# A change to a kernel

A Trainium2 kernel in Tile. Each change is traced through the code before it is run; then its result is given, and at the end why.

## The inputs

From the reference program:

~~~python
D_MODEL = 1024
BATCH = 1
SEQ = 512
DEPTH = 1
CTX_LEN = 256
GRID_W = 64
D_CONV = D_MODEL
CONV_WIDTH = 3
GLA_HEADS = 4
GLA_DK = D_MODEL // (2 * GLA_HEADS)
GLA_DV = D_MODEL // GLA_HEADS
GLA_RANK = 16
GLA_TAU = 16.0
GLA_CHUNK = 64
QK_DIM = GLA_HEADS * GLA_DK
V_DIM = GLA_HEADS * GLA_DV
D_FF = 4 * D_MODEL
N_MOD = 6
RMS_EPS = 1e-6
IN_SPLITS = (D_CONV, D_CONV, D_CONV, QK_DIM, QK_DIM, V_DIM, V_DIM, GLA_RANK, GLA_RANK, D_MODEL, D_MODEL)
N_IN = sum(IN_SPLITS)
kernel_name = "hybrid_shortconv_gla_prefix_dit_block"
_drawn_inputs = setup_inputs
def setup_inputs(seed: int = 0) -> dict:
    key = jax.random.key(seed)
    ks = jax.random.split(key, 24)
    nrm = jax.random.normal
    f32 = jnp.float32
    d = D_MODEL
    return {
        "x": nrm(ks[0], (BATCH, SEQ, d), f32),
        "c": nrm(ks[1], (BATCH, d), f32),
        "ctx": nrm(ks[2], (BATCH, CTX_LEN, d), f32),
        "c_ctx": nrm(ks[3], (d,), f32),
        "w_ada": nrm(ks[4], (DEPTH, d, N_MOD * d), f32) * (0.5 * d ** -0.5),
        "b_ada": nrm(ks[5], (DEPTH, N_MOD * d), f32) * 0.01,
        "g_norm1": 1.0 + 0.01 * nrm(ks[6], (DEPTH, d), f32),
        "w_in": nrm(ks[7], (DEPTH, d, N_IN), f32) * d ** -0.5,
        "b_in": nrm(ks[8], (DEPTH, N_IN), f32) * 0.01,
        "conv_w": nrm(ks[9], (DEPTH, CONV_WIDTH, D_CONV), f32) * CONV_WIDTH ** -0.5,
        "w_conv_out": nrm(ks[10], (DEPTH, D_CONV, d), f32) * D_CONV ** -0.5,
        "w_a2_f": nrm(ks[11], (DEPTH, GLA_RANK, QK_DIM), f32) * GLA_RANK ** -0.5,
        "b_a_f": 1.0 + 0.1 * nrm(ks[12], (DEPTH, QK_DIM), f32),
        "w_a2_b": nrm(ks[13], (DEPTH, GLA_RANK, QK_DIM), f32) * GLA_RANK ** -0.5,
        "b_a_b": 1.0 + 0.1 * nrm(ks[14], (DEPTH, QK_DIM), f32),
        "g_gla_norm": 1.0 + 0.01 * nrm(ks[15], (DEPTH, V_DIM), f32),
        "w_gla_out": nrm(ks[16], (DEPTH, V_DIM, d), f32) * V_DIM ** -0.5,
        "w_o": nrm(ks[17], (DEPTH, d, d), f32) * d ** -0.5,
        "g_norm2": 1.0 + 0.01 * nrm(ks[18], (DEPTH, d), f32),
        "w_up": nrm(ks[19], (DEPTH, d, D_FF), f32) * d ** -0.5,
        "w_down": nrm(ks[20], (DEPTH, D_FF, d), f32) * D_FF ** -0.5,
        "g_final": 1.0 + 0.01 * nrm(ks[21], (d,), f32),
    }
def setup_inputs(seed=0):
    import zlib
    import numpy as np
    out = dict(_drawn_inputs(seed))
    spreads = {}
    factors = {'ctx': 17.419,
     'c_ctx': 25.816,
     'b_ada': 3.232,
     'g_norm1': 21.391,
     'b_in': 23.159,
     'w_a2_f': 5.052,
     'b_a_f': 200.0,
     'w_a2_b': 3.294,
     'b_a_b': 179.631,
     'g_gla_norm': 200.0,
     'g_norm2': 200.0,
     'g_final': 158.323}
    for name, (base, spread) in spreads.items():
        noise = np.random.default_rng([zlib.crc32(name.encode()), seed]).standard_normal(out[name].shape)
        drawn = base * np.exp(spread * noise) if base else spread * noise
        out[name] = __import__('jax').numpy.asarray(drawn.astype(out[name].dtype))
    for name, factor in factors.items():
        out[name] = (out[name] * factor).astype(out[name].dtype)
    return out
~~~

## The kernel

This version passes the check below. Parts that the changes do not touch are left out, as marked.

~~~python
from contextlib import ExitStack
import concourse.bass as bass
import concourse.tile as tile
from concourse import mybir
from concourse._compat import with_exitstack
from concourse.masks import make_identity
F32 = mybir.dt.float32
F32R = mybir.dt.float32r
BF16 = mybir.dt.bfloat16
I32 = mybir.dt.int32
AF = mybir.ActivationFunctionType
ALU = mybir.AluOpType
P = 128
HP = P // 2
D = 1024
SEQ = 512
CTX = 256
KT = D // P
MT = SEQ // P
MC = CTX // P
HEADS = 4
DK = 128
DV = 256
RANK = 16
TAU = 16.0
EPS = 1e-6
GRID_W = 64
D_FF = 4 * D
NFF = D_FF // P
LEVELS = 7
C_XA, C_B, C_C, C_Q, C_K, C_V, C_R = 0, 1024, 2048, 3072, 3584, 4096, 5120
# ... lines 32 to 39 stand in the diff
    es: ExitStack,
    tc: tile.TileContext,
    x, c, ctx, c_ctx, w_ada, b_ada, g_norm1, w_in, b_in, conv_w, w_conv_out,
    w_a2_f, b_a_f, w_a2_b, b_a_b, g_gla_norm, w_gla_out, w_o, g_norm2,
    w_up, w_down, g_final, out,
):
    nc = tc.nc
    x, ctx, w_ada, w_in = x[0], ctx[0], w_ada[0], w_in[0]
    conv_w, w_conv_out, w_gla_out, w_o = conv_w[0], w_conv_out[0], w_gla_out[0], w_o[0]
# ... lines 49 to 57 stand in the diff
            self.engine = engine
        def __getattr__(self, name):
            op = getattr(self.engine, name)
            def traced(*args, **kwargs):
                ins = op(*args, **kwargs)
                if Engine.ordered:
                    tc.keep_in_program_order(ins)
                return ins
            return traced
# ... lines 67 to 74 stand in the diff
    def raw_tile(name):
        return wp.tile([P, 1024], F32, tag="raw", name=name, bufs=NRAW)
    def pinned(ins):
        tc.keep_in_program_order(ins)
    def split(src, hi, lo):
        act.copy(out=hi, in_=src)
        dve.tensor_tensor(out=lo, in0=src, in1=hi.bitcast(F32), op=ALU.subtract)
    def parts_of(name, src):
        got = blk(name + "h", F32R), blk(name + "l", F32R)
        split(src, *got)
        return got
    def weights(name, src):
        raw = raw_tile("r_" + name)
        a, b = src.shape[1], src.shape[2]
        nc.sync.dma_start(out=raw.rearrange("p (a b) -> p a b", a=a), in_=src)
        hi = wp.tile([P, 1024], F32R, tag="hi", name="h_" + name)
# ... lines 91 to 96 stand in the diff
            pe.matmul(ps, l, r, start=False, stop=stop and r is (rl if late else rh))
    def cols(w, c0, n=P):
        return w[:, c0:c0 + n].rearrange("(k p) c -> p k c", p=P)
    def rows(w, k0, c0):
        return w[k0 * P:(k0 + 2) * P, c0:c0 + 512].rearrange("(k p) c -> p k c", p=P)
    def rstd(name, ss, n):
        w = ss.shape[1]
        v = sp.tile([P, w], F32, tag="rs_v", name="v_" + name)
        y = sp.tile([P, w], F32, tag="rs_y", name="y_" + name)
        t = sp.tile([P, w], F32, tag="rs_t", name="t_" + name)
        dve.tensor_scalar(out=v, in0=ss, scalar1=1.0 / n, scalar2=EPS, op0=ALU.mult, op1=ALU.add)
# ... lines 108 to 111 left out
        dve.tensor_scalar(out=t, in0=t, scalar1=-0.5, scalar2=1.5, op0=ALU.mult, op1=ALU.add)
        dve.tensor_tensor(out=y, in0=y, in1=t, op=ALU.mult)
        return y
    def rstd_col(name, first, last, n):
        b, v, y, t = (sp.tile([P, 1], F32, tag="rc_" + i, name=f"{i}_{name}") for i in "bvyt")
        dve.tensor_scalar(out=b, in0=first, scalar1=1.0 / n, scalar2=EPS, op0=ALU.mult, op1=ALU.add)
        act.activation(out=t, in_=last, func=AF.Ln, scale=1.0 / n, bias=b)
        act.activation(out=y, in_=t, func=AF.Exp, scale=-0.5)
        dve.scalar_tensor_tensor(out=v, in0=last, scalar=1.0 / n, in1=b, op0=ALU.mult, op1=ALU.add)
        dve.scalar_tensor_tensor(out=t, in0=y, scalar=y, in1=v, op0=ALU.mult, op1=ALU.mult)
        dve.tensor_scalar(out=t, in0=t, scalar1=-0.5, scalar2=1.5, op0=ALU.mult, op1=ALU.add)
        return y, t
# ... lines 124 to 131 stand in the diff
    def ada_raw(k, q):
        raw = raw_tile(f"wa_{k}_{q}")
        for g in range(2):
            c0 = g * D + k * P
            nc.sync.dma_start(out=raw.rearrange("p (k g m) -> p k g m", k=KT // 2, g=2)[:, :, g, :],
                              in_=w_ada[q * 512:(q + 1) * 512, c0:c0 + P].rearrange("(k p) c -> p k c", p=P))
        return raw
    wa_first = [ada_raw(0, 0)]
    x_tok = []
    for m in range(MT):
        t = (blk(f"x_{m}_0"), blk(f"x_{m}_1"))
        for hf in range(2):
# ... lines 144 to 150 stand in the diff
        return wr
# ... lines 152 to 165 stand in the diff
    vec(nc.gpsimd, vec_a, 16, b_ada)
    vec(nc.gpsimd, vec_a, 64, g_norm1[0])
    vec(nc.gpsimd, vec_a, 72, g_norm2[0])
    vec(nc.gpsimd, vec_a, 80, g_gla_norm[0])
    vec(nc.gpsimd, vec_b, 0, b_in[0:C_LRF])
    vec(nc.gpsimd, vec_b, 48, b_in[C_GA:])
    nc.gpsimd.dma_start(out=vec_b[64:88, :], in_=conv_w.rearrange("t (r q) -> (t r) q", q=P))
    vec(nc.gpsimd, vec_b, 88, b_a_f[0])
    vec(nc.gpsimd, vec_b, 92, b_a_b[0])
    for s, (c0, w) in enumerate(((C_LRF, w_a2_f), (C_LRB, w_a2_b))):
        for i in range(3):
            r0 = 64 * s + 16 * i
            nc.gpsimd.dma_start(out=vec_b[96:97, r0:r0 + 16], in_=b_in[c0:c0 + RANK].unsqueeze(0))
            nc.gpsimd.dma_start(out=a2[r0:r0 + 16, :], in_=w[0])
    nc.sync.dma_start(out=lr_raw, in_=cols(w_in, C_LRF, 2 * RANK))
    col_a = const.tile([P, 88], F32, name="col_a")
    col_b = const.tile([P, 97], F32, name="col_b")
    def ca(i):
        return col_a[:, i:i + 1]
# ... lines 185 to 191 stand in the diff
            dve.scalar_tensor_tensor(out=junk, in0=src, scalar=1.0, in1=src, op0=ALU.mult, op1=ALU.mult, accum_out=dst)
    def scaled(eng, dst, src, scale):
        if eng is act:
            return act.activation(out=dst, in_=src, func=AF.Copy, scale=scale)
        else:
            return dve.tensor_scalar(out=dst, in0=src, scalar1=scale, scalar2=None, op0=ALU.mult)
    def token_sums(toks, ss, m):
        for hf in range(2):
            sum_sq(ss[:, m, hf:hf + 1], toks[m][hf], (act, dve)[hf])
    def token_rstd(name, ss):
        tot = sp.tile([P, ss.shape[1]], F32, tag="rs_s", name="s_" + name)
        dve.tensor_tensor(out=tot, in0=ss[:, :, 0], in1=ss[:, :, 1], op=ALU.add)
        return rstd(name, tot, D)
    def normalized(toks, r, hf, c0=0, c1=512):
# ... lines 206 to 216 left out
    def low_rank_parts(ps, n):
        parts = blk("lrp")[:, 0:n]
        act.copy(out=parts, in_=ps)
        return parts
    def low_rank_sum(parts, n):
        ps = psum("ps_lrs")[:, 0:n]
        pe.matmul(ps, lr_sel, parts, start=True, stop=True)
        return ps
    def constants():
        ps = psum("ps_vb")
        pe.transpose(out=ps[:, 0:97], in_=vec_b, identity=ident[:97, :97])
        dve.tensor_copy(out=col_b, in_=ps[:, 0:97])
        a2h, a2l = blk("a2h", F32R), blk("a2l")
        act.copy(out=a2h, in_=a2)
# ... lines 231 to 238 stand in the diff
    m_01 = const.tile([P, 1], F32, name="m_01")
    m_1, m_2 = row_m[:, 1:2], row_m[:, 2:3]
    a2s = blk("a2s", F32R)
    mod = const.tile([P, KT, 2, 2], F32, name="mod")
    c_hi, c_lo, c_f32, h_f32, wk = [], [], [], [], []
    _, h_hi = big("hh")
    _, h_lo = big("hl")
    def key_weights(k):
        wr = key_raws.pop(k)
        wk.append((blk(f"wkh_{k}", F32R), blk(f"wkl_{k}", F32R)))
        split(wr, *wk[k])
    def mod_products(k):
        psm = psum("ps_mod")
        for kk in range(KT):
            g = slice(32 * (kk % 4), 32 * (kk % 4) + 32)
            w = mod_w[k][kk // 4].rearrange("p (k n) -> p k n", k=KT // 2)
            pe.matmul(psm[g, 0:256], silu_w[:, kk, :], w[:, kk % 4, :], start=kk < 4, stop=kk >= 4)
# ... lines 256 to 262 stand in the diff
        psm = psum("ps_mc")
        for g in range(2):
            pe.matmul(psm[:, 2 * g:2 * g + 2], sm[:, g * P:(g + 1) * P], sel[:, 0:2], start=True, stop=True)
        dve.tensor_scalar(out=mod[:, k, 0, :], in0=psm[:, 0:2], scalar1=ca(16 + k), scalar2=None, op0=ALU.add)
        dve.tensor_scalar(out=mod[:, k, 1, :], in0=psm[:, 2:4], scalar1=ca(24 + k), scalar2=ca(64 + k), op0=ALU.add, op1=ALU.mult)
    def transposed(name, toks, k):
        pst = psum(name)
# ... lines 270 to 272 left out
    def latent_h(k, pst=None):
        pst = pst or transposed("ps_xt", x_tok, k)
        h_f32.append(blk("h_f32"))
        modulated(pst, h_hi[k], h_lo[k], h_f32[k], mod[:, k, 1, 0:1], mod[:, k, 0, 0:1])
    Engine.ordered = True
    dve.tensor_scalar(out=par, in0=par, scalar1=HP - 1, scalar2=None, op0=ALU.bitwise_and)
    dve.tensor_tensor(out=lev, in0=lev, in1=par, op=ALU.bitwise_xor)
    for l in range(LEVELS - 1):
        dve.tensor_scalar(out=masks[:, l, :], in0=lev, scalar1=1 << l, scalar2=None, op0=ALU.is_ge)
    for l in range(LEVELS - 2):
        dve.tensor_tensor(out=masks[:, l, :], in0=masks[:, l, :], in1=masks[:, l + 1, :], op=ALU.subtract)
    dve.tensor_tensor(out=ident2, in0=ident[:, 0:HP], in1=ident[:, HP:P], op=ALU.add)
    dve.tensor_scalar(out=ident2, in0=ident2, scalar1=2.0, scalar2=None, op0=ALU.mult)
    act.copy(out=ones_r, in_=ones)
    tmp_g = const.tile([P, 2, 4], F32, name="tmp_g")
    dve.tensor_reduce(out=tmp_g, in_=ident.rearrange("p (s g r) -> p s g r", s=2, g=4), axis=mybir.AxisListType.X, op=ALU.add)
    dve.tensor_tensor(out=row_m, in0=tmp_g[:, 0, 0:3], in1=tmp_g[:, 1, 0:3], op=ALU.add)
    dve.tensor_tensor(out=m_02, in0=row_m[:, 0:1], in1=row_m[:, 2:3], op=ALU.add)
# ... lines 291 to 297 stand in the diff
                        in_=sel[:, 16 * s:16 * s + 16].unsqueeze(1).to_broadcast([P, 3, RANK]))
    ps = psum("ps_c")
    pe.transpose(out=ps[:, 0:16], in_=vec_a[0:16, :], identity=ident[:16, :16])
    silu_c = const.tile([P, KT, 2], F32, name="silu_c")
    act.activation(out=silu_c, in_=ps[:, 0:16].rearrange("p (s k) -> p k s", s=2), func=AF.Silu)
    dve.tensor_copy(out=silu_w[:, :, 0:2], in_=silu_c)
    mod_w = {0: wa_first}
    pinned(nc.scalar.preload_act_table_set(TABLES))
    ss_x = const.tile([P, MT, 2], F32, name="ss_x")
    for m in range(MT):
        token_sums(x_tok, ss_x, m)
        if m == 2:
            ps = psum("ps_va")
# ... lines 311 to 316 left out
    sm = mod_rows(0, psm)
# ... lines 318 to 333 left out
    for k in range(KT):
# ... lines 335 to 351 left out
        for h in range(HEADS):
            if h == 0 and k + 1 < KT:
                sm = mod_rows(k + 1)
            if h == 2 and k + 1 < KT:
                with tc.high_priority(offset=60):
                    mod_cols(k + 1, sm)
                    latent_h(k + 1)
            mm3(ps_k[h], wk[k][0][:, h * P:(h + 1) * P], wk[k][1][:, h * P:(h + 1) * P], h_hi[k], h_lo[k], st, sp_, st)
        mm3(ps_q0, wq[0][:, k, :], wq[1][:, k, :], h_hi[k], h_lo[k], st, sp_)
    class Stream:
        def __init__(self, plan, ahead):
            self.plan, self.ahead = plan, ahead
            self.done, self.used, self.live, self.ready = 0, 0, 0, {}
# ... lines 365 to 371 stand in the diff
            self.used += 1
            self.pump()
            got, w = self.ready.pop(self.used - 1)
            assert got == name, (got, name)
            return w
        def free(self):
            self.live -= 1
            self.pump()
    plan = [("v", rows(w_in, 2 * g, C_V + 512 * hf)) for hf in range(2) for g in range(KT // 2)]
    plan.append(("q", cols(w_in, C_Q + DK)))
    for j in range(KT):
        plan += [("xa", cols(w_in, C_XA + j * P)), ("c", cols(w_in, C_C + j * P)), ("b", cols(w_in, C_B + j * P))]
        if j in (1, 4):
            plan.append(("q", cols(w_in, C_Q + (2 if j == 1 else 3) * DK)))
# ... lines 386 to 393 stand in the diff
        act.activation(out=hi, in_=ps, func=AF.Identity, bias=cb(96))
        dve.tensor_scalar(out=full, in0=ps, scalar1=cb(96), scalar2=None, op0=ALU.add)
        dve.tensor_tensor(out=full, in0=full, in1=hi.bitcast(F32), op=ALU.subtract)
        dve.tensor_scalar(out=full, in0=full, scalar1=m_1, scalar2=None, op0=ALU.mult)
        dve.scalar_tensor_tensor(out=st, in0=hi.bitcast(F32), scalar=m_02, in1=full, op0=ALU.mult, op1=ALU.add)
        return st
    def log_decay(name, st, h, s, dst):
        n = dst.shape[1]
        ps = psum("ps_g" + name)[:, 0:n]
# ... lines 403 to 412 left out
    v_ctx = [[None, None] for _ in range(MC)]
    lr_lat = low_rank("l", low_rank_sum(lr_parts, SEQ), SEQ)
    q_t[0] = blk("q_0")
    dve.tensor_scalar(out=q_t[0], in0=ps_q0, scalar1=cb(24), scalar2=float(DK) ** -0.5, op0=ALU.add, op1=ALU.mult)
    for h in range(HEADS):
        k_lat.append(blk(f"k_{h}"))
        act.activation(out=k_lat[h], in_=ps_k[h], func=AF.Identity, bias=cb(28 + h))
    ss_c = const.tile([P, MC, 2], F32, name="ss_c")
    for m in range(MC):
        token_sums(c_tok, ss_c, m)
    r_c = token_rstd("c", ss_c)
    for hf in range(2):
        normalized(c_tok, r_c, hf)
# ... lines 426 to 433 stand in the diff
        s0[h] = blk(f"s0_{h}")
        ls = [blk("cls")[:, 0:CTX] for _ in range(2)]
        w = [blk("cw")[:, 0:CTX] for _ in range(2)]
        for s in range(2):
            log_decay("c", lr_ctx[0], h, s, ls[s])
        dve.memset(w[0][:, CTX - 1:CTX], 0.0)
        dve.memset(w[1][:, 0:1], 0.0)
        yield
        dve.tensor_tensor_scan(out=w[0][:, 0:CTX - 1][:, ::-1], data0=ls[0][:, 1:CTX][:, ::-1],
                                     data1=zero[:, 0:CTX - 1], initial=0.0, op0=ALU.add, op1=ALU.add)
        dve.tensor_tensor_scan(out=w[1][:, 1:CTX], data0=ls[1][:, 0:CTX - 1],
                                     data1=zero[:, 0:CTX - 1], initial=0.0, op0=ALU.add, op1=ALU.add)
# ... lines 446 to 449 left out
        ps = psum("ps_kwt")
# ... lines 451 to 457 left out
        ps = psum("ps_s0")
# ... lines 459 to 462 left out
        act.copy(out=s0[h], in_=ps)
    def scores(name, k, q, off):
        ps = psum(name)[:, 0:MT * HP].rearrange("p (c t) -> p c t", c=MT)
# ... lines 466 to 470 left out
    def values_of(name, vt, h):
        got = []
        for m in range(len(vt)):
            if m % 2 == 0:
                hi, lo = blk(name + "h", F32R), blk(name + "l", F32R)
            ms = slice((m % 2) * DV, (m % 2 + 1) * DV)
# ... lines 477 to 481 left out
    def attention(h):
# ... lines 483 to 497 left out
        ps = scores("ps_sd", kk, q, 0)
# ... lines 499 to 554 left out
        for _ in cst:
# ... lines 556 to 563 left out
        for i in range(MT - 1):
            prev, sb = sb, blk("st")
            ps = psum("ps_st")
            for s in range(2):
                m = orders[s][i]
                cs = slice(s * DV, (s + 1) * DV)
# ... lines 570 to 580 left out
        for m in (1, 2, 0, 3):
            ps = psum("ps_o")[:, 0:DV]
            ms = slice(m * P, (m + 1) * P)
            mm3(ps, *(t[:, ms] for t in sc_p), *vl[m], True, False)
            mm3(ps, *(t[:, ms] for t in lpf_p), *st_p[0][m], False, False)
            mm3(ps, *(t[:, ms] for t in lrb_p), *st_p[1][m], False, True)
            dve.tensor_copy(out=v_of(o_tok, m, h), in_=ps)
            sum_sq(ss[:, m:m + 1], ps, act)
# ... lines 589 to 591 left out
        r = rstd("o", ss, DV)
        for m in range(MT):
            scaled(act, v_of(o_tok, m, h), v_of(o_tok, m, h), r[:, m:m + 1])
        heads_done.append(h)
# ... lines 596 to 602 stand in the diff
            nc.gpsimd.memset(acc[hf], 0.0)
            nc.gpsimd.dma_start(out=acc[hf][0:1, :], in_=b_ada[c0:c0 + 512].unsqueeze(0))
        for k in range(KT):
            wa = raw_tile("wa")
            nc.sync.dma_start(out=wa, in_=w_ada[k * P:(k + 1) * P, i * D:(i + 1) * D])
            for hf in range(2):
                dve.scalar_tensor_tensor(out=acc[hf], in0=wa[:, hf * 512:(hf + 1) * 512], scalar=silu_c[:, k, 0:1],
                                               in1=acc[hf], op0=ALU.mult, op1=ALU.add)
            yield
# ... lines 612 to 618 stand in the diff
        for hf in range(2):
            ps = psum("ps_ar")
            pe.matmul(ps, ones_r, parts[hf][0], start=True, stop=False)
            pe.matmul(ps, ones_r, parts[hf][1], start=False, stop=True)
            act.copy(out=acc[hf], in_=ps)
# ... lines 624 to 627 left out
    sh2 = const.tile([P, KT], F32, name="sh2")
    def second_mods():
        yield from ada_sum(3)
        ps = psum("ps_ac")
# ... lines 632 to 636 left out
        for hf in range(2):
# ... lines 638 to 641 left out
    def tiles(name, act, wt):
        ps = psum("ps_" + name)
        for k in range(KT):
            mm3(ps, wt[0][:, k, :], wt[1][:, k, :], act[k][0], act[k][1], k == 0, k == KT - 1)
        return ps
    h_lat = list(zip(h_hi, h_lo))
    def project(name, act=None):
        wt = ws.take(name)
        ps = tiles(name, act or h_lat, wt)
        ws.free()
        return ps
    def context_h():
        for k in range(KT):
            pst = transposed("ps_ct", c_tok, k)
            if k % 2 == 0:
                bh, bl, bf = blk(f"ch_{k}", F32R), blk(f"cl_{k}", F32R), blk("c_f32")
            o = CTX * (k % 2)
            c_hi.append(bh[:, o:o + CTX])
            c_lo.append(bl[:, o:o + CTX])
            c_f32.append(bf[:, o:o + CTX])
            modulated(pst[:, 0:CTX], c_hi[k], c_lo[k], c_f32[k], mod[:, k, 1, 1:2], mod[:, k, 0, 1:2])
    ya, gate, gb, og = [], [], [], []
    def projections():
        for hf in range(2):
            vb = blk(f"vb_{hf}")
            nc.gpsimd.dma_start(out=vb, in_=b_in[C_V + 512 * hf:C_V + 512 * hf + 512].partition_broadcast(P))
            wv = [ws.take("v") for _ in range(KT // 2)]
            for m in range(MT + MC):
                if hf == 0 and m == 2:
                    context_h()
                if hf == 0 and m == MT:
                    ps = psum("ps_lrc")[:, 0:CTX]
# ... lines 674 to 676 left out
                    for h in range(HEADS):
# ... lines 678 to 680 left out
                        if h % 2 == 0:
                            kb = blk(f"kc_{h}")
                        k_ctx.append(kb[:, CTX * (h % 2):CTX * (h % 2) + CTX])
                        act.activation(out=k_ctx[h], in_=ps, func=AF.Identity, bias=cb(28 + h))
                        if h == 0:
                            lr_ctx.append(low_rank("c", low_rank_sum(lr_parts_c, CTX), CTX))
                        if h % 2 == 0:
                            yield
                ps = psum("ps_v")
                for k in range(KT):
                    hh, hl = (h_hi[k], h_lo[k]) if m < MT else (c_hi[k], c_lo[k])
                    ms = slice((m % MT) * P, (m % MT + 1) * P)
                    mm3(ps, hh[:, ms], hl[:, ms], wv[k // 2][0][:, k % 2, :], wv[k // 2][1][:, k % 2, :], k == 0, k == KT - 1)
                    if m == MT + MC - 1 and k % 2:
                        ws.free()
                vt = blk(f"v_{m}_{hf}")
                dve.tensor_tensor(out=vt, in0=ps, in1=vb, op=ALU.add)
                (v_lat if m < MT else v_ctx)[m % MT][hf] = vt
                yield
        def query(h):
            ps = project("q")
            q_t[h] = blk(f"q_{h}")
            dve.tensor_scalar(out=q_t[h], in0=ps, scalar1=cb(24 + h), scalar2=float(DK) ** -0.5, op0=ALU.add, op1=ALU.mult)
        query(1)
        yield
        for j in range(KT):
            xa = blk("xa")
            ps = project("xa")
            act.activation(out=xa, in_=ps, func=AF.Identity, bias=cb(j))
            yield
            ps = project("c")
            dve.scalar_tensor_tensor(out=xa, in0=ps, scalar=cb(16 + j), in1=xa, op0=ALU.add, op1=ALU.mult)
            t = blk("cv")
            act.activation(out=t, in_=xa, func=AF.Copy, scale=cb(64 + 8 + j))
            u3 = xa.rearrange("p (r w) -> p r w", w=GRID_W)
            t3 = t.rearrange("p (r w) -> p r w", w=GRID_W)
            dve.scalar_tensor_tensor(out=t3[:, :, 1:], in0=u3[:, :, :-1], scalar=cb(64 + j), in1=t3[:, :, 1:], op0=ALU.mult, op1=ALU.add)
            dve.scalar_tensor_tensor(out=t3[:, :, :-1], in0=u3[:, :, 1:], scalar=cb(80 + j), in1=t3[:, :, :-1], op0=ALU.mult, op1=ALU.add)
            yield
            ps = project("b")
            dve.scalar_tensor_tensor(out=t, in0=ps, scalar=cb(8 + j), in1=t, op0=ALU.add, op1=ALU.mult)
            ya.append((blk(f"yah_{j}", F32R), blk(f"yal_{j}", F32R)))
            split(t, *ya[j])
            yield
            if j in (1, 4):
                query(2 if j == 1 else 3)
# ... lines 727 to 733 stand in the diff
            pinned(act.activation(out=gate[j], in_=gate[j], func=AF.Sigmoid))
        pinned(nc.scalar.preload_act_table_set(TABLES))
        for j in range(KT):
            ps = project("co", ya)
            dve.tensor_tensor(out=gate[j], in0=gate[j], in1=ps, op=ALU.mult)
            yield
    def gates():
        for j in range(KT):
            ps = project("r")
            rg = blk("rg")
            pinned(act.activation(out=rg, in_=ps, func=AF.Silu, bias=cb(40 + j)))
            pst = transposed("ps_ot", o_tok, j)
            dve.scalar_tensor_tensor(out=rg, in0=pst, scalar=ca(80 + j), in1=rg, op0=ALU.mult, op1=ALU.mult)
            og.append((blk(f"ogh_{j}", F32R), blk(f"ogl_{j}", F32R)))
            split(rg, *og[j])
            yield
        for j in range(KT):
            ps = project("gb")
            gb.append(blk("gb"))
            pinned(act.activation(out=gb[j], in_=ps, func=AF.Sigmoid, bias=cb(56 + j)))
            yield
        pinned(nc.scalar.preload_act_table_set(TABLES))
    att, mods = all_attention(), second_mods()
    for i, _ in enumerate(projections()):
        next(att, None)
        if i >= MODS_FROM:
            next(mods, None)
    for _ in att:
        next(mods, None)
    for _ in gates():
        next(mods, None)
    for _ in mods:
        pass
    y = []
    for j in range(KT):
        ps = project("go", og)
        dve.tensor_tensor(out=gb[j], in0=gb[j], in1=ps, op=ALU.mult)
        dve.tensor_tensor(out=gb[j], in0=gate[j], in1=gb[j], op=ALU.add)
        y.append((blk(f"yh_{j}", F32R), blk(f"yl_{j}", F32R)))
        split(gb[j], *y[j])
    x1 = [[None, None] for _ in range(MT)]
    xr = [[None, None] for _ in range(MT)]
    ss2 = const.tile([P, MT, 2], F32, name="ss2")
    for hf in range(2):
        for m in range(MT):
# ... lines 779 to 785 stand in the diff
        x1[m][hf] = t
    ps_y = [psum("ps_y") for _ in range(MT)]
    for g in range(KT // 2):
        wt = ws.take("wo")
        for i in range(2):
            k = 2 * g + i
            for m in range(MT):
                ms = slice(m * P, (m + 1) * P)
                mm3(ps_y[m], y[k][0][:, ms], y[k][1][:, ms], wt[0][:, i, :], wt[1][:, i, :], k == 0, k == KT - 1)
        ws.free()
    _, h2_hi = big("h2h")
    _, h2_lo = big("h2l")
    wo1 = [ws.take("wo") for _ in range(KT // 2)]
    def second_half(m):
        ms = slice(m * P, (m + 1) * P)
        ps = psum("ps_y")
# ... lines 802 to 805 left out
        with tc.high_priority(offset=150):
            residual1(m, 1, ps)
            y_, t_ = rstd_col("n2", ss2[:, m, 0:1], ss2[:, m, 1:2], D)
            dve.tensor_tensor(out=y_, in0=y_, in1=t_, op=ALU.mult)
            xn = []
            for hf in range(2):
                xn.append(blk("xn"))
                dve.scalar_tensor_tensor(out=xn[hf], in0=x1[m][hf], scalar=y_, in1=ada[4][hf], op0=ALU.mult, op1=ALU.mult)
        return xn
    def second_h(m, xn):
        ms = slice(m * P, (m + 1) * P)
        for hf in range(2):
            ps = psum("ps_h2")
            for i in range(4):
                pe.transpose(out=ps[:, i * P:(i + 1) * P], in_=xn[hf][:, i * P:(i + 1) * P], identity=ident)
            for i in range(4):
                k = 4 * hf + i
                hi, lo, bias = h2_hi[k][:, ms], h2_lo[k][:, ms], sh2[:, k:k + 1]
# ... lines 824 to 839 stand in the diff
                residual1(i, 0, ps_y[i])
        xn = second_half(m)
        if m:
            second_h(m - 1, prev)
        prev = xn
    for f in range(EARLY):
# ... lines 846 to 922 stand in the diff
def kernel(**inputs):
    import numpy as _np
    import concourse.bacc as _bacc
# ... lines 926 to 930 left out
    for name in _INS:
        a = _np.ascontiguousarray(inputs[name])
        arrays[f"in_{name}_dram"] = a
        args.append(nc.dram_tensor(f"in_{name}_dram", a.shape, _mybir.dt.from_np(a.dtype), kind="ExternalInput").ap())
    for i, (shape, dtype) in enumerate(_OUTS):
        dt = _mybir.dt.from_np(_np.dtype(dtype))
        args.append(nc.dram_tensor(f"out_{i}_dram", shape, dt, kind="ExternalOutput").ap())
# ... lines 938 to 940 left out
    got = tuple(r.results[0][f"out_{i}_dram"] for i in range(len(_OUTS)))
    return got[0]
~~~

## The check

Each version is built for the chip and then run in the instruction-level simulator with its race detector on. The run must end, and the outputs must be finite and agree with the reference within bounds. A version can fail by a data race, a semaphore race, a deadlock, NaN or inf, wrong values, a read of memory that it has not written, or a refusal by the build. The simulator fills memory that was never written with NaN and refuses most reads of bytes that still belong to an earlier tile. Tile gives a tile its slot at its first write; tiles of one tag take their slots in the order in which the code first writes them, while other ready work may be reordered; a deadlock over slots is found when the kernel is built.

## Change 1, to the kernel above

~~~diff
--- before.py
+++ after.py
@@ -32,8 +32,10 @@
 C_LRF, C_LRB, C_GA, C_GB = 6144, 6160, 6176, 7200
 NRAW = 4
 NW = 5
-NBLK = 52
+NBLK = 35
+NKEEP = 16
 MODS_FROM = 44
+UP_ORDER = [16 * j + 4 * g + i for g in range(4) for j in range(2) for i in range(4)]
 TABLES = "natural_log_exp_and_others"
 @with_exitstack
 def hybrid_block_kernel(
@@ -49,9 +51,10 @@
     w_up, w_down, b_in, b_ada, out = w_up[0], w_down[0], b_in[0], b_ada[0], out[0]
     const = es.enter_context(tc.tile_pool(name="const", bufs=1))
     wp = es.enter_context(tc.tile_pool(name="wp", bufs=NW))
-    bp = es.enter_context(tc.tile_pool(name="bp", bufs=NBLK))
+    kp = es.enter_context(tc.tile_pool(name="kp", bufs=NKEEP))
     sp = es.enter_context(tc.tile_pool(name="sp", bufs=4))
     pp = es.enter_context(tc.tile_pool(name="pp", bufs=8, space=bass.MemoryType.PSUM))
+    bp = tc.alloc_tile_pool(name="bp", bufs=NBLK)
     class Engine:
         ordered = False
         def __init__(self, engine):
@@ -67,8 +70,10 @@
     act, dve, pe = Engine(nc.scalar), Engine(nc.vector), Engine(nc.tensor)
     def blk(name, dt=F32):
         return bp.tile([P, 512], dt, tag="blk", name=name)
+    def kblk(name, dt=F32):
+        return kp.tile([P, 512], dt, tag="kb", name=name)
     def big(name):
-        t = [bp.tile([P, 4, 512], F32R, tag="big", name=f"{name}_{i}", bufs=4) for i in range(2)]
+        t = [kp.tile([P, 4, 512], F32R, tag="big", name=f"{name}_{i}", bufs=4) for i in range(2)]
         return t, [t[k // 4][:, k % 4, :] for k in range(KT)]
     def psum(name):
         return pp.tile([P, 512], F32, tag="ps", name=name)
@@ -91,6 +96,11 @@
         lo = wp.tile([P, 1024], F32R, tag="lo", name="l_" + name)
         split(raw, hi, lo)
         return hi.rearrange("p (a b) -> p a b", a=a), lo.rearrange("p (a b) -> p a b", a=a)
+    def parted(name, src):
+        hi = wp.tile([P, 1024], F32R, tag="hi", name="h_" + name)
+        lo = wp.tile([P, 1024], F32R, tag="lo", name="l_" + name)
+        split(src, hi, lo)
+        return hi.rearrange("p (a b) -> p a b", a=2), lo.rearrange("p (a b) -> p a b", a=2)
     def mm3(ps, lh, ll, rh, rl, start, stop, late=False):
         pe.matmul(ps, lh, rh, start=start, stop=False)
         for l, r in ((ll, rh), (lh, rl)) if late else ((lh, rl), (ll, rh)):
@@ -124,8 +134,8 @@
     def vec(eng, dst, r0, src):
         n = src.shape[0] // P
         eng.dma_start(out=dst[r0:r0 + n, :], in_=src.rearrange("(r q) -> r q", q=P))
-    vec_a = const.tile([88, P], F32, name="vec_a")
-    vec_b = const.tile([97, P], F32, name="vec_b")
+    vec_a = bp.tile([88, P], F32, name="vec_a", bufs=1)
+    vec_b = bp.tile([97, P], F32, name="vec_b", bufs=1)
     tc.keep_in_program_order(nc.scalar.preload_act_table_set("silu_and_others"))
     vec(nc.sync, vec_a, 0, c[0])
     vec(nc.sync, vec_a, 8, c_ctx)
@@ -144,7 +154,7 @@
             nc.sync.dma_start(out=t[hf], in_=x[m * P:(m + 1) * P, hf * 512:(hf + 1) * 512])
         x_tok.append(t)
     wa_first.append(ada_raw(0, 1))
-    lr_raw = const.tile([P, KT, 2 * RANK], F32, name="lr_raw")
+    lr_raw = bp.tile([P, KT, 2 * RANK], F32, name="lr_raw", bufs=1)
     def key_raw(k):
         wr = blk(f"wk_{k}")
         nc.sync.dma_start(out=wr, in_=w_in[k * P:(k + 1) * P, C_K:C_K + 512])
@@ -152,14 +162,14 @@
     key_raws = {0: key_raw(0)}
     ident = const.tile([P, P], F32, name="ident")
     make_identity(nc, ident)
-    lev = const.tile([P, HP], I32, name="lev")
-    par = const.tile([P, HP], I32, name="par")
+    lev = bp.tile([P, HP], I32, name="lev", bufs=1)
+    par = bp.tile([P, HP], I32, name="par", bufs=1)
     nc.gpsimd.iota(lev, pattern=[[1, HP]], base=0, channel_multiplier=0)
     nc.gpsimd.iota(par, pattern=[[0, HP]], base=0, channel_multiplier=1)
     ones = const.tile([P, P], F32, name="ones")
     nc.gpsimd.memset(ones, 1.0)
     a2 = blk("a2")
-    silu_w = const.tile([P, KT, 32], F32, name="silu_w")
+    silu_w = bp.tile([P, KT, 32], F32, name="silu_w", bufs=1)
     tc.keep_in_program_order(nc.vector.memset(silu_w, 0.0))
     nc.gpsimd.memset(a2, 0.0)
     nc.gpsimd.memset(vec_b[96:97, :], 0.0)
@@ -185,7 +195,7 @@
     def cb(i):
         return col_b[:, i:i + 1]
     def sum_sq(dst, src, eng):
-        junk = bp.tile([P, src.shape[1]], BF16, tag="junk", name="junk", bufs=2)
+        junk = kp.tile([P, src.shape[1]], BF16, tag="junk", name="junk", bufs=2)
         if eng is act:
             act.activation(out=junk, in_=src, func=AF.Square, accum_out=dst)
         else:
@@ -231,8 +241,8 @@
         dve.tensor_tensor(out=a2l, in0=a2, in1=a2h.bitcast(F32), op=ALU.subtract)
         dve.tensor_scalar(out=a2l, in0=a2l, scalar1=m_2, scalar2=None, op0=ALU.mult)
         dve.scalar_tensor_tensor(out=a2s, in0=a2h.bitcast(F32), scalar=m_01, in1=a2l, op0=ALU.mult, op1=ALU.add)
-    masks = const.tile([P, LEVELS - 1, HP], I32, name="masks")
-    ident2 = const.tile([P, HP], F32, name="ident2")
+    masks = bp.tile([P, LEVELS - 1, HP], I32, name="masks", bufs=1)
+    ident2 = bp.tile([P, HP], F32, name="ident2", bufs=1)
     ones_r = const.tile([P, P], F32R, name="ones_r")
     row_m = const.tile([P, 3], F32, name="row_m")
     m_02 = const.tile([P, 1], F32, name="m_02")
@@ -256,7 +266,7 @@
         return psm
     def mod_rows(k, psm=None):
         psm = psm or mod_products(k)
-        sm = sp.tile([P, 256], F32, tag="sm", name="sm", bufs=2)
+        sm = bp.tile([P, 256], F32, tag="sm", name="sm", bufs=2)
         act.copy(out=sm, in_=psm[:, 0:256])
         return sm
     def mod_cols(k, sm):
@@ -291,7 +301,7 @@
     dve.tensor_tensor(out=m_01, in0=row_m[:, 0:1], in1=row_m[:, 1:2], op=ALU.add)
     sel = const.tile([P, 32], F32, name="sel")
     dve.tensor_reduce(out=sel, in_=ident.rearrange("p (g c) -> p c g", g=4), axis=mybir.AxisListType.X, op=ALU.add)
-    lr_sel = const.tile([P, P], F32, name="lr_sel")
+    lr_sel = bp.tile([P, P], F32, name="lr_sel", bufs=1)
     dve.memset(lr_sel, 0.0)
     for s in range(2):
         dve.tensor_copy(out=lr_sel[:, 64 * s:64 * s + 48].rearrange("p (i r) -> p i r", i=3),
@@ -365,7 +375,7 @@
         def pump(self):
             while self.done < len(self.plan) and self.live < NW and self.done < self.used + self.ahead:
                 name, src = self.plan[self.done]
-                self.ready[self.done] = (name, weights(name, src))
+                self.ready[self.done] = (name, src() if callable(src) else weights(name, src))
                 self.done += 1
                 self.live += 1
         def take(self, name):
@@ -386,8 +396,8 @@
     for name, w, c0 in (("ga", w_in, C_GA), ("co", w_conv_out, 0), ("r", w_in, C_R), ("gb", w_in, C_GB), ("go", w_gla_out, 0)):
         plan += [(name, cols(w, c0 + j * P)) for j in range(KT)]
     plan += [("wo", rows(w_o, 2 * g, 512 * hf)) for hf in range(2) for g in range(KT // 2)]
-    plan += [("up", cols(w_up, f * P)) for f in range(NFF)]
-    plan += [("dn", w_down[f * P:(f + 1) * P, :].rearrange("p (a b) -> p a b", a=2)) for f in range(NFF)]
+    plan += [("up", cols(w_up, f * P)) for f in UP_ORDER]
+    plan += [("dn", lambda n=n, p=p: down_weights(n, p)) for n in range(7) for p in range(NFF // 4)]
     ws = Stream(plan, 3)
     def low_rank(name, ps, n):
         full, hi, st = blk("lrf_" + name)[:, 0:n], blk("lrh_" + name, F32R)[:, 0:n], blk("lrs_" + name, F32R)[:, 0:n]
@@ -426,8 +436,8 @@
     lr_ctx = []
     def v_of(vt, cc, h):
         return vt[cc][h // 2][:, (h % 2) * DV:(h % 2 + 1) * DV]
-    o_tok = [[blk(f"o_{m}_{hf}") for hf in range(2)] for m in range(MT)]
-    zero = const.tile([P, CTX], F32, name="zero")
+    o_tok = [[kblk(f"o_{m}_{hf}") for hf in range(2)] for m in range(MT)]
+    zero = bp.tile([P, CTX], F32, name="zero", bufs=1)
     nc.gpsimd.memset(zero, 0.0)
     s0 = [None] * HEADS
     def ctx_state(h):
@@ -596,7 +606,7 @@
     heads_done = []
     ada = {}
     def ada_sum(i):
-        acc = (blk("acc0"), blk("acc1"))
+        acc = (kblk("acc0"), kblk("acc1")) if i == 5 else (blk("acc0"), blk("acc1"))
         ada[i] = acc
         for hf in range(2):
             c0 = i * D + hf * 512
@@ -612,7 +622,8 @@
     def ada_rows(i):
         yield from ada_sum(i)
         acc = ada[i]
-        parts = [(blk("ah", F32R), blk("al", F32R)) for _ in range(2)]
+        new = kblk if i == 5 else blk
+        parts = [(new("ah", F32R), new("al", F32R)) for _ in range(2)]
         for hf in range(2):
             split(acc[hf], *parts[hf])
         yield
@@ -727,7 +738,7 @@
                 yield
         for j in range(KT):
             ps = project("ga")
-            gate.append(blk("ga"))
+            gate.append(kblk("ga"))
             act.activation(out=gate[j], in_=ps, func=AF.Identity, bias=cb(48 + j))
             yield
         for j in range(KT):
@@ -779,7 +790,7 @@
             xr[m][hf] = blk("xr")
             nc.sync.dma_start(out=xr[m][hf], in_=x[m * P:(m + 1) * P, hf * 512:(hf + 1) * 512])
     def residual1(m, hf, ps):
-        t = blk(f"x1_{m}_{hf}")
+        t = kblk(f"x1_{m}_{hf}")
         dve.tensor_tensor(out=t, in0=ps, in1=ada[2][hf], op=ALU.mult)
         dve.tensor_tensor(out=t, in0=t, in1=xr[m][hf], op=ALU.add)
         sum_sq(ss2[:, m, hf:hf + 1], t, act)
@@ -824,16 +835,11 @@
                 pt = ps[:, i * P:(i + 1) * P]
                 act.activation(out=hi, in_=pt, func=AF.Identity, bias=bias)
                 dve.scalar_tensor_tensor(out=lo, in0=pt, scalar=bias, in1=hi.bitcast(F32), op0=ALU.add, op1=ALU.subtract)
-    u, EARLY = [], 3
+    EARLY = 3
     early = []
     def up_half(ps, wt, n0):
         for k in range(KT):
             mm3(ps[:, n0:n0 + 256], wt[0][:, k, :], wt[1][:, k, :], h2_hi[k][:, n0:n0 + 256], h2_lo[k][:, n0:n0 + 256], k == 0, k == KT - 1)
-    def relu_sq(f, ps):
-        t = blk(f"u_{f}")
-        act.activation(out=t, in_=ps, func=AF.Relu)
-        act.activation(out=t, in_=t, func=AF.Square)
-        u.append(t)
     for m in range(MT):
         if m == 0:
             for i in range(MT):
@@ -846,77 +852,133 @@
         early.append((psum("ps_u"), ws.take("up")))
         up_half(*early[f], 0)
     second_h(MT - 1, prev)
+    bp.release()
+    mp = es.enter_context(tc.tile_pool(name="mp", bufs=1, reuse_waits="tile"))
+    ug = [None] * (NFF // 4)
+    def relu_sq(f, ps):
+        g, i = f // 4, f % 4
+        if ug[g] is None:
+            ug[g] = mp.tile([P, 2, 4, 256], F32, tag="ug", name=f"ug_{g}", bufs=NFF // 4)
+        t = kblk("relu")
+        act.activation(out=t, in_=ps, func=AF.Relu)
+        act.activation(out=ug[g][:, :, i, :], in_=t.rearrange("p (n c) -> p n c", n=2), func=AF.Square)
     for f in range(EARLY):
         up_half(*early[f], 256)
         ws.free()
         relu_sq(f, early[f][0])
     h2 = list(zip(h2_hi, h2_lo))
     last_mod = ada_rows(5)
+    NG = NFF // 8
+    a_1 = [lambda g=g: ug[g][:, 0] for g in range(NG)]
+    s_1 = [lambda g=g: ug[g][:, 1] for g in range(NG)]
+    a_2 = [lambda g=g: ug[NG + g][:, 0] for g in range(NG)]
+    a_22 = [lambda g=g: ug[NG + g][:, 1] for g in range(NG)]
+    LEFT = (a_2, a_1, s_1, s_1, a_2, s_1, a_22)
+    def left_step(n, g):
+        if n == 2:
+            dve.tensor_tensor(out=s_1[g](), in0=s_1[g](), in1=a_22[g](), op=ALU.subtract)
+        elif n == 3:
+            dve.tensor_tensor(out=s_1[g](), in0=s_1[g](), in1=a_1[g](), op=ALU.subtract)
+        elif n == 4:
+            dve.tensor_tensor(out=a_2[g](), in0=a_2[g](), in1=s_1[g](), op=ALU.add)
+        elif n == 5:
+            dve.scalar_tensor_tensor(out=s_1[g](), in0=s_1[g](), scalar=-1.0, in1=a_22[g](), op0=ALU.mult, op1=ALU.subtract)
+    def left_parts(n, b):
+        src = LEFT[n][b // 2]()[:, 2 * (b % 2):2 * (b % 2) + 2].rearrange("p a b -> p (a b)")
+        got = [mp.tile([P, 512], F32R, tag="ap" + i, name=f"ap{i}_{n}_{b}", bufs=3) for i in "hl"]
+        split(src, *got)
+        return [t.rearrange("p (a m c) -> p a m c", a=2, m=2) for t in got]
+    t_big = [kp.tile([P, 4, 512], F32, tag="big", name=f"t_{i}", bufs=4) for i in range(4)]
+    t_raw = [t_big[p // 2][:, 2 * (p % 2):2 * (p % 2) + 2, :] for p in range(8)]
+    def quarter(j, hf, p):
+        return rows(w_down, 16 * j + 2 * p, 512 * hf)
+    def added(dst, src):
+        nc.gpsimd.dma_start(out=dst, in_=src, accum_op=ALU.add)
+    def down_weights(n, p):
+        flat = t_raw[p].rearrange("p a b -> p (a b)")
+        if n in (0, 4, 5):
+            raw = raw_tile(f"r_dn{n}")
+            r3 = raw.rearrange("p (a b) -> p a b", a=2)
+            nc.sync.dma_start(out=r3, in_=quarter(*{0: (1, 0), 4: (1, 1), 5: (0, 1)}[n], p))
+            if n == 5:
+                added(r3, quarter(1, 1, p))
+            return parted("dn", raw)
+        if n == 1:
+            nc.sync.dma_start(out=t_raw[p], in_=quarter(0, 0, p))
+        else:
+            added(t_raw[p], quarter(*{2: (0, 1), 3: (1, 1), 6: (1, 0)}[n], p))
+        return parted("dn", flat)
+    for f in UP_ORDER[EARLY:]:
+        relu_sq(f, project("up", h2))
+        next(last_mod, None)
+        if f >= NFF // 2 and f % 4 == 3:
+            left_step(2, f // 4 - NG)
     gf = []
     for hf in range(2):
-        gf.append(blk(f"gf_{hf}"))
+        gf.append(kblk(f"gf_{hf}"))
         nc.gpsimd.dma_start(out=gf[hf], in_=g_final[hf * 512:(hf + 1) * 512].partition_broadcast(P))
-    def u_split(f):
-        s = (blk("uh", F32R), blk("ul", F32R))
-        split(u[f], *s)
-        return s
-    us = {}
-    for f in range(EARLY, NFF):
-        relu_sq(f, project("up", h2))
-        next(last_mod, None)
-        if f >= NFF - 2:
-            us[f - NFF + 2] = u_split(f - NFF + 2)
-    TAIL = 4
-    ps_d = [[psum("ps_d") for _ in range(2)] for _ in range(MT)]
-    def down(f, m, hf, wt):
-        ms = slice(m * P, (m + 1) * P)
-        mm3(ps_d[m][hf], us[f][0][:, ms], us[f][1][:, ms], wt[0][:, hf, :], wt[1][:, hf, :], f == 0, f == NFF - 1)
-    for f in range(NFF - TAIL):
-        us[f + 2] = u_split(f + 2)
-        wt = ws.take("dn")
-        for m in range(MT):
-            for hf in range(2):
-                down(f, m, hf, wt)
-        ws.free()
-    wd = []
-    for f in range(NFF - TAIL, NFF):
-        if f + 2 < NFF:
-            us[f + 2] = u_split(f + 2)
-        wd.append(ws.take("dn"))
     ss3 = const.tile([P, MT, 3], F32, name="ss3")
-    for m in range(MT):
-        ms, last = slice(m * P, (m + 1) * P), m == MT - 1
-        pieces = [(0, 0, 512), (1, 0, 256), (1, 256, 512)] if last else [(0, 0, 512), (1, 0, 512)]
-        tmp = [blk("x2_tmp") for _ in range(2)]
-        for i, (hf, c0, c1) in enumerate(pieces):
-            cs = slice(c0, c1)
-            ps, x2, tt = ps_d[m][hf][:, cs], x1[m][hf][:, cs], tmp[hf][:, cs]
-            if i == 2:
-                dve.tensor_tensor(out=tt, in0=ps, in1=ada[5][hf][:, cs], op=ALU.mult)
-                dve.tensor_tensor(out=x2, in0=x2, in1=tt, op=ALU.add)
-                ps = psum("ps_e")[:, cs]
-            for f, wt in zip(range(NFF - TAIL, NFF), wd):
-                mm3(ps, us[f][0][:, ms], us[f][1][:, ms], wt[0][:, hf, cs], wt[1][:, hf, cs], i == 2 and f == NFF - TAIL, f == NFF - 1)
-            with tc.high_priority(offset=100 if last else 0):
-                dve.tensor_tensor(out=tt, in0=ps, in1=ada[5][hf][:, cs], op=ALU.mult)
-                dve.tensor_tensor(out=x2, in0=x2, in1=tt, op=ALU.add)
-                sum_sq(ss3[:, m, i:i + 1], x2, act)
-                if last and i == 1:
-                    dve.tensor_tensor(out=ss3[:, m, 0:1], in0=ss3[:, m, 0:1], in1=ss3[:, m, 1:2], op=ALU.add)
-            if m >= MT - 2:
-                (dve if i == 2 else nc.gpsimd).tensor_tensor(out=tt, in0=x2, in1=gf[hf][:, cs], op=ALU.mult)
-        with tc.high_priority(offset=100 if last else 0):
-            y3, t3 = rstd_col("n3", ss3[:, m, 0:1], ss3[:, m, i:i + 1], D)
-            if not last:
-                dve.tensor_tensor(out=y3, in0=y3, in1=t3, op=ALU.mult)
+    def product(n, ps, first, last, parts, upto=16):
+        for b in range(2 * NG):
+            if b % 2 == 0 and 2 <= n < 5:
+                left_step(n + 1, b // 2)
+            lp = parts.pop(0)
+            nxt = (n, b + 2) if b + 2 < 2 * NG else (n + 1, b + 2 - 2 * NG)
+            wt = ws.take("dn")
+            for i in range(2):
+                for m in range(2):
+                    mm3(ps[m], lp[0][:, i, m, :], lp[1][:, i, m, :], wt[0][:, i, :], wt[1][:, i, :], first and b + i == 0, last and b == 2 * NG - 1 and i == 1)
+            ws.free()
+            if nxt[0] < 7:
+                parts.append(left_parts(*nxt))
+    def pair(name):
+        return [psum(name) for _ in range(2)]
+    def add_to(m, hf, src):
+        t = kblk("x2_tmp")
+        dve.tensor_tensor(out=t, in0=src, in1=ada[5][hf], op=ALU.mult)
+        dve.tensor_tensor(out=x1[m][hf], in0=x1[m][hf], in1=t, op=ALU.add)
+    def finished(m):
         for hf in range(2):
-            if last:
-                dve.tensor_scalar(out=tmp[hf], in0=tmp[hf], scalar1=y3, scalar2=t3, op0=ALU.mult, op1=ALU.mult)
-            elif m == MT - 2:
-                scaled(act, tmp[hf], tmp[hf], y3)
-            else:
-                dve.scalar_tensor_tensor(out=tmp[hf], in0=x1[m][hf], scalar=y3, in1=gf[hf], op0=ALU.mult, op1=ALU.mult)
-            (nc.sync, act)[hf].dma_start(out=out[m * P:(m + 1) * P, hf * 512:(hf + 1) * 512], in_=tmp[hf])
+            sum_sq(ss3[:, m, hf:hf + 1], x1[m][hf], act)
+        y3, t3 = rstd_col("n3", ss3[:, m, 0:1], ss3[:, m, 1:2], D)
+        dve.tensor_tensor(out=y3, in0=y3, in1=t3, op=ALU.mult)
+        for hf in range(2):
+            dve.scalar_tensor_tensor(out=x1[m][hf], in0=x1[m][hf], scalar=y3, in1=gf[hf], op0=ALU.mult, op1=ALU.mult)
+            (nc.sync, act)[hf].dma_start(out=out[m * P:(m + 1) * P, hf * 512:(hf + 1) * 512], in_=x1[m][hf])
+    parts = [left_parts(0, 0), left_parts(0, 1)]
+    ps_b = pair("ps_db")
+    product(0, ps_b, True, True, parts)
+    ps_a = pair("ps_da")
+    product(1, ps_a, True, True, parts)
+    for m in range(2):
+        add_to(m, 0, ps_b[m])
+        add_to(m, 0, ps_a[m])
+    ps_c = pair("ps_dc")
+    product(2, ps_c, True, True, parts)
+    q = []
+    for m in range(2):
+        q.append(kblk("q"))
+        act.copy(out=q[m], in_=ps_c[m])
+    product(3, ps_a, False, True, parts)
+    for m in range(2):
+        t = mp.tile([P, 512], F32, tag="tmp", name="w", bufs=1)
+        dve.tensor_tensor(out=t, in0=q[m], in1=ps_a[m], op=ALU.subtract)
+        add_to(m, 1, t)
+    ps_b = pair("ps_db")
+    product(4, ps_b, True, True, parts)
+    for m in range(2):
+        add_to(m, 1, ps_b[m])
+        finished(m)
+    product(5, ps_a, False, True, parts)
+    for m in range(2):
+        dve.tensor_tensor(out=q[m], in0=q[m], in1=ps_a[m], op=ALU.subtract)
+        add_to(2 + m, 1, q[m])
+        add_to(2 + m, 0, ps_a[m])
+    ps_d = pair("ps_dd")
+    product(6, ps_d, True, True, parts)
+    for m in range(2):
+        add_to(2 + m, 0, ps_d[m])
+        finished(2 + m)
 _INS = ['x', 'c', 'ctx', 'c_ctx', 'w_ada', 'b_ada', 'g_norm1', 'w_in', 'b_in', 'conv_w', 'w_conv_out',
         'w_a2_f', 'b_a_f', 'w_a2_b', 'b_a_b', 'g_gla_norm', 'w_gla_out', 'w_o', 'g_norm2', 'w_up', 'w_down', 'g_final']
 _OUTS = [((1, 512, 1024), 'float32')]
~~~

### Trace

1. Hunks in order.
 - Constants: NBLK 52→35, NKEEP=16, UP_ORDER.
 - Pools: `kp` is new; `bp` becomes a hand-released pool opened last.
 - `kblk` (tag "kb") and `big` now in `kp`; new helper `parted`.
 - vec_a, vec_b, lr_raw, lev, par, silu_w, masks, ident2, sm, lr_sel, zero move to `bp`; junk moves to `kp`.
 - `pump` accepts callables; "up" is reordered; "dn" has 7×8 lambda entries.
 - o_tok, gate, x1 and the row-5 acc/parts move to "kb".
 - `bp.release()`, then pool `mp` (tags ug, aph, apl, tmp).
 - The down projection becomes seven half-size products with DMA accumulation and a new tail.

2. Algebra. Let A be the squared activations by token half and f half, B be `w_down` by row half and column half. `a_1`=A11, `s_1`=A21, `a_2`=A12, `a_22`=A22; `quarter(j,hf,p)` is B(j+1,hf+1).
 - n=0: A12·B21 in ps_b. n=1: A11·B11 in ps_a. Their sum is C11; both go to `add_to(m, 0, ..)`.
 - n=2: q=(A21−A22)(B11+B12).
 - n=3: ps_a becomes U = A11B11+(A21−A22−A11)(B11+B12+B22).
 - q−U = A11B12+A11B22−(A21−A22)B22. n=4 adds (A12+A21−A22−A11)B22, which leaves A11B12+A12B22 = C12.
 - n=5: left operand −(A21−A22−A11)−A22 = A11−A21, right B12+B22. ps_a becomes V = A21B11−A22(B11+B12+B22).
 - q−V = A21B12+A22B22 = C22. n=6 plus V: A22(B11+B12+B22+B21)+V = A21B11+A22B21 = C21.
 All four quarters are right.

3. Does q survive? `q[m]` is copied from ps_c; n=3 writes `t`, in tag "tmp", not q; only after n=5 is q overwritten. The algebra holds in the code's order.

4. Up order. UP_ORDER starts 0,1,2,3,16,17,18,19,4; `range(EARLY)` is 0,1,2, the plan's first three. At f=19, `left_step(2, 19//4 - 4)` is g=0, with ug[0] and ug[4] both complete. The last f is 31, g=3. No left step reads an unwritten part of ug.

5. Left-operand timing: can a step overwrite s_1[g] before its parts are taken? In product 2, trip b=2g, `left_step(3, g)` runs; parts (2,2g) and (2,2g+1) were appended in trips 2g−2 and 2g−1, or earlier by product 1 for g=0. At b=6, (3,0) is taken after `left_step(3,0)` at b=0. The same holds for a_2 in product 3 and s_1 in product 4. At most three part pairs live, `bufs=3`: the current lp, one waiting and the new one.

6. Indices. A part is a contiguous [P, 2, 256] piece, viewed a=2, m=2, c=128; `lp[0][:, i, m, :]` is [128,128]. f = 2b+i, and `rows(w_down, 16*j + 2*p, ..)` with p=b gives the same rows. Output [128,512], one bank.

7. Right operand. n=1 loads t_raw; n=2, 3, 6 add to it; n=4, 5 use raw tiles. n=5 loads B12 and accumulates B22 into the same raw tile. The Trainium skill warns that an accumulating DMA is ordered with nothing beside it and must wait for earlier accesses, and that accumulation must go through GpSimd. `added` uses `nc.gpsimd`, and both accesses go through Tile tiles, whose tracked RAW/WAR/WAW makes the waits. Tag "big" holds h (4), h2 (4), then t_big (4). The first t_big write is an n=1 weight, pumped at earliest during product 0, after the last up matmul in code. It closes.

8. PSUM. ps_a is started in product 1, read by VectorE, and continued with start=False in products 3 and 5. The Trainium skill (PSUM) states that `last_mm` has no effect on the bits and that a synchronised read of a partial sum is allowed. ps_a keeps its bank and no other first matmul lands there. At most ps_a, ps_b, ps_c and an added pair: 8 banks suffice.

9. Uses of `bp` after release. Later code calls `kblk`, `mp.tile`, `raw_tile`, `parted`, sp and const. ada[2] and ada[4] (blk) are last read in residual1 and second_half, both before release; the row-5 acc and parts are kb. x1, gf, junk, h2 are in kp. Nothing later reads bp in printed lines.

10. "kb" slots (16). o_tok 8 + gate 8 = 16 exactly, dead before x1 comes. Then x1 8 + acc 2 + parts 4 + relu = 15. Later x1 8 + acc 2 + gf 2 + q 2 = 14, two left for x2_tmp, which frees at once. No cycle.

11. Space. bp is 70 KiB + 8.75 KiB = 78.75; mp is ug 64 + parts 12 + tmp 2 = 78, so it fits the released area. kp 32+32+2 = 66 KiB. kp+bp = 144.75 against the former 138+8.75 = 146.75. The total shrinks by about 2 KiB.

12. "blk" slots (35). At the end of gates: og 16, gb 8, ada[2] and ada[4] 4 = 28. In the y loop each j adds two y tiles and frees one gb. At `lo` of j=6: og 16, gb[6] and gb[7], y 14, ada 4 = 36. Is that a deadlock? og is released by j=7's matmuls, later in code but on TensorE. They need wt (split earlier, since the stream runs up to 3 ahead), a PSUM bank (free) and og. None needs y_6. If `keep_in_program_order` binds each engine's own stream, TensorE proceeds, og frees and VectorE's write takes a slot. If all engines were bound into one sequence, the build would stop here.

13. Step 12 is not certain: the printed lines do not define that call. The engines have separate streams, and ready work may be reordered, which favours the per-engine reading. The attention phase also runs in 35 slots: projections hold ya 16, v 12, k_lat 4 and more, while heads release theirs; deciding lines are left out there. Moving o_tok and gate out takes 16 of the 17 slots removed.

14. Accuracy. The seven products use the same hi/lo split in FP32; intermediates are a few times the result, so errors grow by a small factor. The final normalisation keeps the scale.

15. Weighing: algebra, timing and lifetimes close. The riskiest new access is the accumulating DMA into t_raw after the earlier split, closed by Tile's dependency tracking on `t_raw[p]`. The remaining risk is a slot deadlock on "blk" at yl_6 or in attention, possible only under a stricter order than the lines establish. Forecast: it passes, with deadlock second.

Verdict before the run: it passes the check (chance of passing: 66 in 100).

### Result

The version deadlocked.

~~~text
DeadlockException: Deadlock detected!
Tile h_v_1251 (needed by I-1253, InstTensorCopy from kernel.py::65) is waiting for a slot of tag 'hi' of pool 'wp' (bufs=5); all of that tag's slots are held by h_v_740, h_v_746, h_v_752, h_v_758, h_v_764.
Tile r_xa_1654 (needed by I-1655, InstDMACopy from kernel.py::94) is waiting for a slot of tag 'raw' of pool 'wp' (bufs=4); all of that tag's slots are held by r_q_1334, r_v_1249, r_v_1261, r_v_1328.
Tile c_f32_884 (needed by I-886, InstActivation from kernel.py::65) is waiting for a slot of tag 'blk' of pool 'bp' (bufs=35); all of that tag's slots are held by a2s_149, c_f32_869, ch_0_867, ch_2_882, cl_0_868, k_0_692, k_1_694, k_2_696, k_3_698, lpb_798, lpf_795, lrb_796, lrf_797, lrs_l_684, q_0_690, scd_818, v_0_0_793, v_1_0_854, vb_0_736, wkh_0_246, wkh_1_278, wkh_2_294, wkh_3_346, wkh_4_398, wkh_5_459, wkh_6_515, wkh_7_567, wkl_0_247, wkl_1_279, wkl_2_295, wkl_3_347, wkl_4_399, wkl_5_460, wkl_6_516, wkl_7_568.
If the tiles on a line above must be live at the same time, raise bufs= for their tag or give some of them another tag.
  line 1000, in kernel: with _tile.TileContext(nc) as tc:
~~~

## Trying a fix

The blk line waits for `c_f32_884`, written in `context_h`. Its 35 holders include sixteen key-weight tiles, `wkh_0` to `wkh_7` and `wkl_0` to `wkl_7`. They are freed only by the context key products, which the code places after `context_h`. Those products need `c_hi` and `c_lo`, so the wait closes a circle. The `hi` and `raw` lines, with 5 and 4 slots, are streamed weights probably stalled behind it. `NBLK = 35` set it off: the sixteen "kb" slots were meant for `o_tok` and `gate`, neither written by then. A repair can lend those slots to earlier tiles. Eight `wkh` tiles precede `o_tok`, and eight `ch`/`cl` tiles precede `yah`. Moving `yah` and later `gb` there, with `gate` back in blk, also relieves the convolution loop and the `y` loop.

~~~diff
--- before.py
+++ after.py
@@ -33,5 +33,5 @@
 NRAW = 4
 NW = 5
-NBLK = 35
+NBLK = 36
 NKEEP = 16
 MODS_FROM = 44
@@ -256,5 +256,5 @@
     def key_weights(k):
         wr = key_raws.pop(k)
-        wk.append((blk(f"wkh_{k}", F32R), blk(f"wkl_{k}", F32R)))
+        wk.append((kblk(f"wkh_{k}", F32R), blk(f"wkl_{k}", F32R)))
         split(wr, *wk[k])
     def mod_products(k):
@@ -666,5 +666,5 @@
             pst = transposed("ps_ct", c_tok, k)
             if k % 2 == 0:
-                bh, bl, bf = blk(f"ch_{k}", F32R), blk(f"cl_{k}", F32R), blk("c_f32")
+                bh, bl, bf = kblk(f"ch_{k}", F32R), kblk(f"cl_{k}", F32R), blk("c_f32")
             o = CTX * (k % 2)
             c_hi.append(bh[:, o:o + CTX])
@@ -731,5 +731,5 @@
             ps = project("b")
             dve.scalar_tensor_tensor(out=t, in0=ps, scalar=cb(8 + j), in1=t, op0=ALU.add, op1=ALU.mult)
-            ya.append((blk(f"yah_{j}", F32R), blk(f"yal_{j}", F32R)))
+            ya.append((kblk(f"yah_{j}", F32R), blk(f"yal_{j}", F32R)))
             split(t, *ya[j])
             yield
@@ -739,5 +739,5 @@
         for j in range(KT):
             ps = project("ga")
-            gate.append(kblk("ga"))
+            gate.append(blk("ga"))
             act.activation(out=gate[j], in_=ps, func=AF.Identity, bias=cb(48 + j))
             yield
@@ -761,5 +761,5 @@
         for j in range(KT):
             ps = project("gb")
-            gb.append(blk("gb"))
+            gb.append(kblk("gb"))
             pinned(act.activation(out=gb[j], in_=ps, func=AF.Sigmoid, bias=cb(56 + j)))
             yield
~~~

During `context_h` the two tags together offer 52 slots, as before the change, and "kb" holds exactly 8 `wkh` and 8 `ch`/`cl`. The extra blk slot restores the old total of 146.75 KiB. In the `y` loop blk peaks at 36. The risk is head 0's attention: after the key products eight "kb" slots stay reserved for `o_tok`, leaving 44 for everything else, and the lines that set its need are left out. A pass is slightly favoured. Chance of passing: 57 in 100.

The patched version stopped with an error in the simulator.

~~~text
RuntimeError: I-7749: start=False matmul into ps_da_7383 outside an open accumulation group in that PSUM bank (none started, already stopped, or the data belongs to another group): missing start=True?
~~~

### A second try, on top of the first

The deadlock of change 1 is gone. The build finished, and a second fault that it hid now shows. Instruction I-7749 is a `start=False` matmul into `ps_da_7383`. `product(1, ps_a, True, True, parts)` ends its accumulation group with `stop=True`. `product(3, ps_a, False, True, parts)` then enters the same bank without a start, and `product(5, ..)` repeats the slip. Trace step 8 relied on the hardware's indifference to the stop flag, while the check requires an open group. Holding the group open across VectorE reads would lean on a simulator rule that is not shown. Separate groups avoid it: `ps_a` keeps the second product, new pairs take the fourth and sixth, and `add_to` and the subtractions from `q` sum them. Each VectorE instruction still has one PSUM input.

~~~diff
--- before.py
+++ after.py
@@ -954,4 +954,5 @@
         add_to(m, 0, ps_b[m])
         add_to(m, 0, ps_a[m])
+        add_to(2 + m, 0, ps_a[m])
     ps_c = pair("ps_dc")
     product(2, ps_c, True, True, parts)
@@ -960,9 +961,11 @@
         q.append(kblk("q"))
         act.copy(out=q[m], in_=ps_c[m])
-    product(3, ps_a, False, True, parts)
+        dve.tensor_tensor(out=q[m], in0=q[m], in1=ps_a[m], op=ALU.subtract)
+    ps_u3 = pair("ps_du")
+    product(3, ps_u3, True, True, parts)
     for m in range(2):
-        t = mp.tile([P, 512], F32, tag="tmp", name="w", bufs=1)
-        dve.tensor_tensor(out=t, in0=q[m], in1=ps_a[m], op=ALU.subtract)
-        add_to(m, 1, t)
+        dve.tensor_tensor(out=q[m], in0=q[m], in1=ps_u3[m], op=ALU.subtract)
+        add_to(m, 1, q[m])
+        add_to(2 + m, 0, ps_u3[m])
     ps_b = pair("ps_db")
     product(4, ps_b, True, True, parts)
@@ -970,9 +973,10 @@
         add_to(m, 1, ps_b[m])
         finished(m)
-    product(5, ps_a, False, True, parts)
+    ps_v5 = pair("ps_dv")
+    product(5, ps_v5, True, True, parts)
     for m in range(2):
-        dve.tensor_tensor(out=q[m], in0=q[m], in1=ps_a[m], op=ALU.subtract)
+        dve.tensor_tensor(out=q[m], in0=q[m], in1=ps_v5[m], op=ALU.subtract)
         add_to(2 + m, 1, q[m])
-        add_to(2 + m, 0, ps_a[m])
+        add_to(2 + m, 0, ps_v5[m])
     ps_d = pair("ps_dd")
     product(6, ps_d, True, True, parts)
~~~

Every product now starts and stops its own group, so no matmul enters a closed one. The sums are unchanged: `q` loses products 1, 3 and 5 in turn, and the lower left quarter gains the same three before product 6. No SBUF tile is added, the `tmp` tile goes, and the pairs fit 8 banks. The remaining risks are the accumulating DMAs and the accuracy of the seven products. Passing is likely. Chance of passing: 80 in 100.

The patched version passed the check.

The run confirms that the two patches together pass: the slots suffice, and every product opens its own accumulation group. No hunk was run alone, and the patched version was not run on a chip. The patch cures the deadlock and really closes the group fault. It gives up summing three products in `ps_a`, with more VectorE steps instead, and puts `gate` back in "blk". That only the context key products free the key weights rests partly on left-out lines. The first try's peak of 36 "blk" tiles in the `y` loop is one too many; the printed lines give 35. The second try does add SBUF tiles: `add_to(2 + m, 0, ..)` now runs after four products instead of two, and each call takes an `x2_tmp` tile. It adds no tag and no slot, because these tiles share the 16 "kb" slots.

## Why change 1 failed

The slot rule comes from the message: a tile waits until a slot of its tag is free. Before the change 52 "blk" slots covered `context_h`. The second rule is the simulator's: as this kernel writes it, a `start=False` matmul needs an open group in its bank. By the Trainium skill's page on PSUM, a stop leaves the written bits set, so for that fault only the checker is shown to object.

On a chip. The build stops while the instructions are being ordered, so no program exists and nothing reaches a chip.

The trace in hindsight. Step 13 went wrong: "Moving o_tok and gate out takes 16 of the 17 slots removed." It assumed those 16 were live at every peak. They are first written later than `context_h`. The step never counted `wkh_k`, `wkl_k`, `ch_k` or `cl_k`.

The printed lines gave most of the count. When `context_h` ends: 16 key weights, 8 `ch`/`cl`, at least one `c_f32`, four `k_h`, `q_0`, `vb_0` and two `v_m_0` make at least 33. With `a2s` and `lrs_l`, both in the message, it is at least 35, before any attention tile, and `next(att, None)` has already started attention. Step 15 then called a slot deadlock "possible only under a stricter order than the lines establish"; that was false, since the slots ran out under the order that the build uses.

Step 12 put the tightest place in the y loop. Its sum of 36 at `yl_6` is right, but the build stopped much earlier. By the same count the patched version, with `gate` in "blk" and `gb` in "kb", reaches 35 there, because `gate[6]` is last read before the split; it has 36 slots.

Step 8 asked what the chip does after a stop, and not whether the check lets a matmul continue a group that product 1 had closed with `last` set to True.

To carry over. When a change cuts a tag's slots and moves some tiles to another tag, count the live tiles at every phase, including long-lived weights awaiting a later reuse. Credit a moved tile only at phases where it has been written and is still in use. Where a bank is written again later, compare the start and stop flags of all its matmuls in order.
